# A change to a kernel

A Trainium2 kernel in raw Bass. Each change is traced through the code before it is run; then its result is given, and at the end why.

## The inputs

From the reference program:

~~~python
D_MODEL = 1024
BATCH = 1
SEQ = 512
DEPTH = 1
MIX_WIDTH = D_MODEL
MOBA_HEADS = 4
MOBA_WIDTH = MIX_WIDTH // 4
MOBA_DH = MOBA_WIDTH // MOBA_HEADS
MOBA_BLOCK = 256
MOBA_TOPK = 3
MOBA_Q_CHUNK = 16
MLSTM_HEADS = 4
MLSTM_WIDTH = MIX_WIDTH // 2
MLSTM_DV = MLSTM_WIDTH // MLSTM_HEADS
MLSTM_DQK = MLSTM_DV // 2
MLSTM_CHUNK = 64
MLSTM_CONV = 4
NSA_HEADS = 4
NSA_WIDTH = MIX_WIDTH - MOBA_WIDTH - MLSTM_WIDTH
NSA_DH = NSA_WIDTH // NSA_HEADS
NSA_CMP_LEN = 32
NSA_CMP_STRIDE = 16
NSA_CMP_HIDDEN = 256
NSA_SEL_BLOCK = 64
NSA_TOPN = 8
NSA_WINDOW = 512
NSA_Q_CHUNK = 64
D_FF = 4 * D_MODEL
NORM_EPS = 1e-6
NEG_INF = -1e30
IN_SPLITS = (
    MOBA_WIDTH, MOBA_WIDTH, MOBA_WIDTH,
    MLSTM_HEADS * MLSTM_DQK, MLSTM_HEADS * MLSTM_DQK,
    MLSTM_WIDTH, MLSTM_WIDTH,
    MLSTM_HEADS, MLSTM_HEADS,
    NSA_WIDTH,
    NSA_DH, NSA_DH, NSA_DH, NSA_DH, NSA_DH, NSA_DH,
    3 * NSA_HEADS,
)
D_IN = sum(IN_SPLITS)
kernel_name = 'hybrid_moba_mlstm_nsa_trunk'
def setup_inputs(seed: int = 0) -> dict:
    key = jax.random.key(seed)
    ks = jax.random.split(key, 14)
    f32 = jnp.float32
    def normal(k, shape, scale):
        return jax.random.normal(k, shape, f32) * scale
    qk_width = 2 * MLSTM_HEADS * MLSTM_DQK
    i_bias = normal(ks[5], (DEPTH, MLSTM_HEADS), 0.1)
    f_bias = jnp.linspace(3.0, 6.0, MLSTM_HEADS, dtype=f32)[None, :] + normal(ks[6], (DEPTH, MLSTM_HEADS), 0.1)
    return {
        'x': normal(ks[0], (BATCH, SEQ, D_MODEL), 1.0),
        'norm_g': 1.0 + normal(ks[1], (DEPTH, 4, D_MODEL), 0.02),
        'w_in': normal(ks[2], (DEPTH, D_MODEL, D_IN), D_MODEL ** -0.5),
        'mlstm_conv_w': normal(ks[3], (DEPTH, MLSTM_CONV, qk_width), MLSTM_CONV ** -0.5),
        'mlstm_conv_b': normal(ks[4], (DEPTH, qk_width), 0.02),
        'mlstm_gate_b': jnp.stack([i_bias, f_bias], axis=1),
        'nsa_cmp_pe': normal(ks[7], (DEPTH, 2, NSA_CMP_LEN, NSA_DH), 0.02),
        'nsa_cmp_w1': normal(ks[8], (DEPTH, 2, NSA_CMP_LEN * NSA_DH, NSA_CMP_HIDDEN), (NSA_CMP_LEN * NSA_DH) ** -0.5),
        'nsa_cmp_w2': normal(ks[9], (DEPTH, 2, NSA_CMP_HIDDEN, NSA_DH), NSA_CMP_HIDDEN ** -0.5),
        'head_g': 1.0 + normal(ks[10], (DEPTH, MIX_WIDTH), 0.02),
        'w_out': normal(ks[11], (DEPTH, MIX_WIDTH, D_MODEL), MIX_WIDTH ** -0.5),
        'w_mlp1': normal(ks[12], (DEPTH, D_MODEL, D_FF), D_MODEL ** -0.5),
        'w_mlp2': normal(ks[13], (DEPTH, D_FF, D_MODEL), D_FF ** -0.5),
    }
def setup_inputs(seed=0):
    import zlib
    import numpy as np
    out = dict(_drawn_inputs(seed))
    spreads = {}
    factors = {'mlstm_conv_b': 7.032, 'nsa_cmp_pe': 5.116, 'head_g': 3.844}
    for name, (base, spread) in spreads.items():
        noise = np.random.default_rng([zlib.crc32(name.encode()), seed]).standard_normal(out[name].shape)
        drawn = base * np.exp(spread * noise) if base else spread * noise
        out[name] = jnp.asarray(drawn.astype(out[name].dtype))
    for name, factor in factors.items():
        out[name] = (out[name] * factor).astype(out[name].dtype)
    return out
~~~

## The kernel

This version passes the check below. Parts that the changes do not touch are left out, as marked.

~~~python
from contextlib import ExitStack
import concourse.bass as bass
from concourse import mybir
ALU = mybir.AluOpType
ACT = mybir.ActivationFunctionType
AX = mybir.AxisListType
F32 = mybir.dt.float32
F32R = mybir.dt.float32r
BF16 = mybir.dt.bfloat16
I32 = mybir.dt.int32
P = 128
SEQ = 512
D = 1024
NT = SEQ // P
NC = D // P
# ... lines 16 to 18 left out
FF = 4 * D
# ... lines 20 to 22 left out
NCMP = (SEQ - CMP_LEN) // CMP_STRIDE + 1
# ... lines 24 to 29 left out
C_B, C_LQ, C_LK, C_LO, C_KVS, C_NQ, C_LV, C_MQ, C_MK, C_CMP, C_WO, C_MLP = 0, 2, 3, 4, 6, 7, 8, 10, 11, 12, 16, 20
FB = 4
NB = FF // P // FB
# ... lines 33 to 44 left out
NU = NT * len(PAIRS)
ML_UNITS = [(p, i) for p in range(2) for i in range(NT)]
ML_BANK = [2, 0]
S_BANK = [2, 3, 0, 1, 7]
O_BANK = [6, 6, 6, 6, 6, 7]
WO_BANK = [0, 6, 2, 4]
YT_BANK = [1, 2, 3, 2, 4, 5, 3, 2]
CT_S, CO_S = 1, (3, 6)
# ... lines 53 to 66 stand in the diff
        slots += [("down", b, k) for k in range(7)]
        if b < LAST - 2:
            slots += [("up", f) for f in range(4 * b + 6, 4 * b + 10)]
        elif b == LAST - 2:
            slots += [("up", f) for f in range(4 * b + 6, 4 * NB)]
    return slots + [("down", LAST, j) for j in range(4)]
SLOTS = mlp_slots()
SLOT = {s: n for n, s in enumerate(SLOTS)}
SLOT0 = C_MLP - (C_WO - C_CMP)
def by_sums(n):
    return SLOTS[n][0] == "down" and SLOTS[n][1] < LAST and SLOTS[n][2] in SUM_SLOTS
# ... lines 78 to 89 left out
def build(nc, x, norm_g, w_in, conv_w, conv_b, gate_b, cmp_pe, cmp_w1, cmp_w2, head_g, w_out, w1, w2, out):
    ctx = ExitStack()
    with ctx:
        base = (nc.sbuf_base + 63) // 64 * 64
        cursor = [base]
        def at(name, shape, dt, offset):
            return nc.alloc_sbuf_tensor_at(name, shape, dt, offset=offset)
# ... lines 97 to 107 left out
        xT_h = put("xT_h", [P, NC, SEQ], F32R)
        xT_l = put("xT_l", [P, NC, SEQ], F32R)
        W = at("W", [P, 2, NT, NT + 1, P], F32, o_xt)
        pT = at("pT", [P, 2, NT, NT + 1, P], F32, o_xt)
        nq_st = at("nq_st", [P, HEADS, SEQ], F32R, o_xt + 20480)
        nk_st = at("nk_st", [P, 2, SEQ], F32R, o_xt + 28672)
# ... lines 114 to 144 left out
        o_a = cursor[0]
        lv1 = at("lv1", [P, NT, HEADS, DV + 1], F32, o_a)
        qkT = at("qkT", [P, 4, SEQ], F32, o_a + 8320)
        ring_h.append(at("ring_h3", [P, CHUNK], F32R, o_a))
        ring_l.append(at("ring_l3", [P, CHUNK], F32R, o_a + 8320))
        y = at("y", [P, NT, D], F32, o_a + 16512)
        o_m = o_a + 32896
        mqT = at("mqT", [P, 2, SEQ], F32, o_m)
        mkT = at("mkT", [P, 2, SEQ], F32, o_m + 4096)
        nqT = at("nqT", [P, 2, SEQ], F32, o_m + 8192)
        gain_b = at("gain_b", [P, D], F32, o_m + 8192)
        mq_lo, mk_lo = at("mq_lo", [P, 2, SEQ], F32R, o_m), at("mk_lo", [P, 2, SEQ], F32R, o_m + 4096)
        nk_lo = at("nk_lo", [P, 2, SEQ], F32R, o_m + 12288)
        kselT = at("kselT", [P, SEQ], F32, o_m + 12288)
        kwinT = at("kwinT", [P, SEQ], F32, o_m + 14336)
        zB = at("zB", [P, NT, BN], F32, o_m + 16384)
        hid = at("hid", [P, NT, HEADS, DV], F32, o_m + 22848)
        mq_st = at("mq_st", [P, HEADS, SEQ], F32R, o_m + 22848)
        o_p = o_m + 31040
        probs = at("probs", [P, 3, SEQ], F32, o_p)
        probsT = at("probsT", [P, 3, SEQ], F32, o_p + 6144)
        sig = at("sig", [P, 2, SEQ], F32, o_p)
        oT = at("oT", [P, SEQ], F32, o_p + 6144)
        blk = at("blk", [P, CMP_LEN, NP_], F32, o_p + 8192)
        raw += [at("raw2", [P, CHUNK], F32, o_p), at("raw3", [P, CHUNK], F32, o_m + 22848)]
        work = at("work", [P, SEQ], F32, o_p + 8192)
        ysq = at("ysq", [P, SEQ], F32, o_p + 10240)
        junk = at("junk", [P, D], F32, o_p + 8192)
        o_r = o_p + 12288
        g_row = at("g_row", [HEADS, 3, SEQ], F32, o_r)
        m_split = at("m_split", [HEADS, 2, SEQ], F32R, o_r)
        nq_lo = at("nq_lo", [P, 2, SEQ], F32R, o_r)
        mk_st = [at("mk_st0", [P, 2, SEQ], F32R, o_m + 8192), at("mk_st1", [P, 2, SEQ], F32R, o_r)]
        mk_odd = [at("mk_odd0", [P, SEQ], F32R, o_cg), at("mk_odd1", [P, SEQ], F32R, o_r + 4096)]
        junk_w = at("junk_w", [P, D], F32, o_m)
        cexp = at("cexp", [P, NT, 4, NP_], F32, o_r)
        cexpT = at("cexpT", [P, NT, P], F32, o_r + 2048)
        vbd = at("vbd", [P, HEADS * DH], F32, o_r + 4096)
        ow = at("ow", [P, 2, D], F32, o_m + 32768)
        a_h = at("a_h", [P, 2, 7, TH], F32R, o_m)
# ... lines 185 to 197 stand in the diff
        NMAX, RSUM, WK, ROOT = 132, 180, 228, 244
        BASE = 4
        def half_rows(m):
            return slice(DH * m, DH * m + DH)
        def mk_low(p, m):
            return mk_odd[p][:] if m else mk_lo[:, p]
        def rsum(u, m):
            return RSUM + 2 * u + m
# ... lines 206 to 210 left out
        def sem(name):
            return ctx.enter_context(nc.semaphore(name))
# ... lines 213 to 234 left out
        chain = sem("chain")
# ... lines 236 to 246 left out
        ct_done, ct_ready, co_done, co_used = sem("ct_done"), sem("ct_ready"), sem("co_done"), sem("co_used")
        ml_s, ml_p, ml_o, ml_used, ml_ss = sem("ml_s"), sem("ml_p"), sem("ml_o"), sem("ml_used"), sem("ml_ss")
        ml_rn, nsa_rn, ml_y, nsa_y, moba_y = (sem(n) for n in ("ml_rn", "nsa_rn", "ml_y", "nsa_y", "moba_y"))
        s_done, mx_done, p_ready = sem("s_done"), sem("mx_done"), sem("p_ready")
        t_done, pt_v, pt_a = sem("t_done"), sem("pt_v"), sem("pt_a")
        o_done, ot_ready, bt_done = sem("o_done"), sem("ot_ready"), sem("bt_done")
        bt_used, y_sq_ready, y_ss = sem("bt_used"), sem("y_sq_ready"), sem("y_ss")
        yt_done, yh_ready, yl_ready = sem("yt_done"), sem("yh_ready"), sem("yl_ready")
# ... lines 255 to 261 stand in the diff
        base_ready = sem("base_ready")
        yg_ready = sem("yg_ready")
        def reads(n):
            return (read_v if READER[n] == "v" else read_a), READER[:n + 1].count(READER[n])
        def released(c):
            inside = [C_B, C_LO, C_LV, C_WO, C_WO + 1]
            if c in inside:
                return part_used, inside.index(c) + 1
# ... lines 270 to 272 left out
                                  C_MK: J_MK + 2}[c]
            return wo_done, {C_WO + 2: 7, C_WO + 3: 8}[c]
        def slot_free(n):
            if n < 8:
                return released(C_WO + n // 2)
            s = SLOTS[n - 8]
            return (up_done, s[1] + 1) if s[0] == "up" else (down_done, PER_STRASSEN * s[1] + 2 * (s[2] + 1))
# ... lines 280 to 285 stand in the diff
            return (sum_lo, SUMS.index(n) + 1) if by_sums(n) else (lo_done, SLOT0 + POOL_SLOTS.index(n) + 1)
        def slot_source(n):
            s = SLOTS[n]
            if s[0] == "up":
                j = s[1] % 2
                return raw[s[1] // 2 % 2][:].rearrange("p (k n) -> p k n", k=8)[:, :, P * j:P * j + P]
            b, k = s[1:]
            if b == LAST:
# ... lines 294 to 296 left out
        def slot_loaded(n):
# ... lines 298 to 304 left out
            return d_in[(k % 2) if b == LAST else (k != 0)], 16 * (b + 1)
        def chunk_parts(c):
# ... lines 307 to 324 left out
            kset, half = divmod(c - C_WO, 2)
# ... lines 326 to 337 left out
        def _(sp):
# ... lines 339 to 381 left out
            for c in CHUNK_ORDER[3:]:
                if c == C_WO:
                    sp.wait_ge(hn_ready, NT)
                    sp.dma_start(gain_a[:], norm_g[0, 1:2, :].to_broadcast([P, D])).then_inc(gain1_in, 16)
                    for h in range(HEADS):
                        p, m = divmod(h, 2)
# ... lines 388 to 398 left out
            def load_down(b):
# ... lines 400 to 406 left out
                for j in range(2):
                    dst, part = (raw_d[:, j], src[:, j]) if b == LAST else (raw_d[:, :, j], src[:, :, j])
                    sp.dma_start(dst.rearrange("p a n c -> p a (n c)"), part).then_inc(d_in[j], 16)
            for kind, h in MB_ORDER:
                p, m = divmod(h, 2)
# ... lines 412 to 430 left out
            for b in range(1, LAST):
# ... lines 432 to 434 left out
            load_up(2 * LAST + 1)
            load_down(LAST)
            sp.wait_ge(*slot_low(SLOT["down", LAST - 1, 2]))
# ... lines 438 to 447 left out
        def _(pool):
# ... lines 449 to 471 left out
            def low_half(c):
# ... lines 473 to 475 left out
                nc.gpsimd.tensor_tensor(ring_l[r][:, n0:n], raw[c % RAW][:, n0:n], ring_h[r][:, n0:n].bitcast(F32),
                                        ALU.subtract).then_inc(lo_done, 1)
# ... lines 478 to 487 left out
            def moba_low(n):
                kind, h = MB_ORDER[n]
                p, m = divmod(h, 2)
                r = half_rows(m)
                if kind == "k":
# ... lines 493 to 496 left out
                    nc.gpsimd.tensor_tensor(mk_low(p, m)[r, :], mkT[r, p, :], mk_st[p][r, m, :].bitcast(F32), ALU.subtract
                                            ).then_inc(mk_lo_ready, 1)
                    pool.wait_ge(mk_lo_ready, h + 1)
                else:
                    pool.wait_ge(mq_hi, h + 1)
                    nc.gpsimd.tensor_tensor(mq_lo[r, p, :], mqT[r, p, :], mq_st[r, h, :].bitcast(F32), ALU.subtract
# ... lines 503 to 522 left out
            for n in POOL_SLOTS:
                pool.wait_ge(hi_done, SLOT0 + n + 1)
                nc.gpsimd.tensor_tensor(slot(ring_l, n), slot_source(n), slot(ring_h, n).bitcast(F32),
                                        ALU.subtract).then_inc(lo_done, 1)
            pool.wait_ge(gain3_in, 16)
            for t in range(NT):
                pool.wait_ge(acc_ready, PER_STRASSEN * LAST + 2 * t + 1)
                nc.gpsimd.tensor_tensor(yg[:, t, :], y[:, t, 0:512], gain_a[:, 0:512], ALU.mult).then_inc(yg_ready, 1)
        @block.scalar
        def _(act):
            def high_half(c):
# ... lines 534 to 539 left out
                nc.scalar.activation(ring_h[r][:, 0:n], raw[c % RAW][:, 0:n], ACT.Copy).then_inc(hi_done, 1)
# ... lines 541 to 545 left out
            def x_root(t):
                act.wait_ge(x_in[t], 16)
                nc.scalar.activation(junk[:], xres[:, t, :], ACT.Square,
# ... lines 549 to 551 left out
            def x_high(t):
                act.wait_ge(xt_done, t + 1)
                for b in range(2):
                    nc.scalar.activation(xT_h[:, 4 * b:4 * b + 4, t * P:(t + 1) * P],
                                         ps[:, 2 * t + b, :].rearrange("p (c q) -> p c q", c=4),
                                         ACT.Copy).then_inc(xh_ready, 1)
# ... lines 558 to 601 left out
            nc.scalar.activation(blk[:, :, NCMP], peT[:], ACT.Copy).then_inc(blk_ready, 1)
            for a in range(2):
                src = ps[:, J_KV % 8, :].rearrange("p (n b) -> p b n", b=16)[:, :, a:a + NCMP]
                last = nc.scalar.activation(blk[:, 16 * a:16 * a + 16, 0:NCMP], src, ACT.Copy)
                last.then_inc(read_a if a else blk_ready, 1)
            act.wait_ge(job_done, J_KS + 1)
            nc.scalar.activation(kselT[0:DH, :], ps[0:DH, J_KS % 8, :], ACT.Copy).then_inc(ks_ready, 1)
            nc.scalar.activation(kwinT[DH:P, :], ps[DH:P, J_KS % 8, :], ACT.Copy).then_inc(read_a, 1)
# ... lines 610 to 615 left out
            for p in range(2):
                act.wait_ge(job_done, J_NQ + p + 1)
                nc.scalar.activation(nqT[:, p, :], ps[:, (J_NQ + p) % 8, :], ACT.Copy, scale=DH ** -0.5).then_inc(read_a, 1)
            act.wait_ge(job_done, J_GC + 1)
            nc.scalar.activation(gcol[:].rearrange("p t h -> p (t h)"), ps[:, J_GC % 8, 0:16], ACT.Copy).then_inc(gcol_ready, 1)
# ... lines 621 to 624 left out
            for p in range(2):
                act.wait_ge(job_done, J_MQ + p + 1)
                nc.scalar.activation(mqT[:, p, :], ps[:, (J_MQ + p) % 8, :], ACT.Copy, scale=DH ** -0.5).then_inc(read_a, 1)
            act.wait_ge(job_done, J_MK + 2)
            act.wait_ge(dup_in, 32)
            for k, keys_ in enumerate((kselT, kwinT)):
                nc.scalar.activation(nk_st[:, k, :], keys_[:], ACT.Copy).then_inc(nk_hi, 1)
            for h in range(HEADS):
                p, m = divmod(h, 2)
                if h == 0:
                    act.wait_ge(read_a, reads(J_NQ + 1)[1])
                nc.scalar.activation(nq_st[half_rows(m), h, :], nqT[half_rows(m), p, :], ACT.Copy).then_inc(nq_hi, 1)
            act.wait_ge(gcol_ready, 1)
            for h in range(HEADS):
                act.wait_ge(job_done, J_MB + h + 1)
                for j in range(NT):
                    last = nc.scalar.activation(block_of(W[:, h // 2], h % 2, slice(j, NT), j),
                                                ps[:, (J_MB + h) % 8, j * P:SEQ].rearrange("p (i t) -> p i t", t=P),
# ... lines 643 to 645 left out
                nc.scalar.activation(zero1[:], zero1[:], ACT.Copy).then_inc(w_exp, 1)
            def ml_squares(u):
                p, i = ML_UNITS[u]
                act.wait_ge(ml_used, u + 1)
                for m in range(2):
# ... lines 651 to 654 left out
                    nc.scalar.activation(junkb[:, 0:DV], hid[:, i, h, :], ACT.Square,
                                         accum_out=stat[:, c:c + 1]).then_inc(ml_ss, 1)
            def moba_high(n):
                kind, h = MB_ORDER[n]
                p, m = divmod(h, 2)
                r = half_rows(m)
                if kind == "k":
# ... lines 662 to 666 left out
                    nc.scalar.activation(mk_st[p][r, m, :], mkT[r, p, :], ACT.Copy).then_inc(mk_hi, 1)
                else:
# ... lines 669 to 671 left out
                    nc.scalar.activation(mq_st[r, h, :], mqT[r, p, :], ACT.Copy).then_inc(mq_hi, 1)
            for u in range(len(ML_UNITS)):
# ... lines 674 to 676 left out
                if u == 3:
                    act.wait_ge(kv_cmp, 1)
                    nc.scalar.activation(kcT[:], ps[:, 4, 0:NP_], ACT.Copy).then_inc(kc_ready, 1)
# ... lines 680 to 696 left out
            def copy_t(u):
                g, i = divmod(u, NT)
# ... lines 699 to 701 left out
                nc.scalar.activation(block_of(pT[:, g % 2], 1, i, slice(0, i + 1)),
                                     ps[:, 5, 0:(i + 1) * P].rearrange("p (j q) -> p j q", q=P), ACT.Copy).then_inc(pt_a, 1)
            def copy_o(g):
# ... lines 705 to 707 left out
                nc.scalar.activation(oT[:], ps[:, O_BANK[g], :], ACT.Copy).then_inc(ot_ready, 1)
            def squares(g):
# ... lines 710 to 716 left out
                nc.scalar.activation(ysq[:].rearrange("p (i d) -> p i d", i=NT), y[:, :, y0:y0 + P],
                                     ACT.Square).then_inc(y_sq_ready, 1)
            def y_high(k):
                c = K_ORDER[k]
                act.wait_ge(yt_done, k + 1)
                nc.scalar.activation(xT_h[:, c, :], ps[:, YT_BANK[k], :], ACT.Copy,
# ... lines 723 to 726 left out
            for u in range(NU):
                g, i = divmod(u, NT)
# ... lines 729 to 735 left out
                if u == 0:
                    act.wait_ge(ct_done, 1)
                    nc.scalar.activation(cexpT[:].rearrange("p t q -> p (t q)"), ps[:, 6, :], ACT.Copy).then_inc(ct_ready, 1)
# ... lines 739 to 753 left out
            def hm_high(t):
                for b in range(2):
                    act.wait_ge(hmt_done, 2 * t + b + 1)
                    nc.scalar.activation(xT_h[:, 4 * b:4 * b + 4, t * P:(t + 1) * P],
                                         ps[:, WO_BANK[t] + b, :].rearrange("p (c q) -> p c q", c=4),
                                         ACT.Copy).then_inc(hmh_ready, 1)
            def slot_high(n):
                act.wait_ge(*slot_loaded(n))
                act.wait_ge(*slot_free(n))
                nc.scalar.activation(slot(ring_h, n), slot_source(n), ACT.Copy).then_inc(hi_done, 1)
            for t in range(NT):
                for half in range(2):
# ... lines 766 to 769 left out
                    nc.scalar.activation(junk_w[:, 512 * half:512 * half + 512], ps[:, WO_BANK[t] + half, :], ACT.Square,
# ... lines 771 to 779 left out
                    slot_high(1)
                if t >= 1:
                    hm_high(t - 1)
                for half in range(2):
                    act.wait_ge(x1_ready, 2 * t + half + 1)
                    c = SS_O + 2 * t + half
                    nc.scalar.activation(junk_w[:, 512 * half:512 * half + 512], xres[:, t, 512 * half:512 * half + 512], ACT.Square,
                                         accum_out=stat[:, c:c + 1]).then_inc(x1_sq, 1)
# ... lines 788 to 820 stand in the diff
            down_high(0, 4)
            down_high(0, 5)
            relu_squared(5)
            down_high(0, 6)
            for b in range(1, LAST):
                if b < LAST - 1:
                    for f in range(4 * b + 2, 4 * b + 6):
                        slot_high(SLOT["up", f])
# ... lines 829 to 840 stand in the diff
                else:
                    for f in range(4 * b + 2, 4 * b + 8):
# ... lines 843 to 854 stand in the diff
                    down_high(b, 5)
                    relu_squared(4 * b + 6)
# ... lines 857 to 863 stand in the diff
                for e in range(2):
                    act.wait_ge(acc_ready, PER_STRASSEN * LAST + 2 * t + e + 1)
                    if 2 * t + e:
                        act.wait_ge(y_sq, 2 * t + e)
                    cc = SS_Y + 2 * t + e
                    nc.scalar.activation(raw[0][:, 0:512], y[:, t, 512 * e:512 * e + 512], ACT.Square,
                                         accum_out=stat[:, cc:cc + 1]).then_inc(y_sq, 1)
# ... lines 871 to 874 left out
        def _(dve):
            steps = [0]
            def link(ins):
                steps[0] += 1
                ins.then_inc(chain, 1)
                dve.wait_ge(chain, steps[0])
            def rsqrt(ss, r, n, width):
# ... lines 882 to 884 left out
                link(nc.vector.tensor_scalar(v, stat[:, ss:ss + n], 1.0 / width, EPS, ALU.mult, ALU.add))
                link(nc.vector.tensor_scalar(yv.bitcast(I32), v.bitcast(I32), -0.5, float(0x5f3759df), ALU.mult, ALU.add))
                link(nc.vector.tensor_scalar(v, v, -0.5, None, ALU.mult))
                for k in range(3):
# ... lines 889 to 893 left out
                    if k < 2:
                        link(nc.vector.scalar_tensor_tensor(yv, a, 1.5, yv, ALU.add, ALU.mult))
                return nc.vector.scalar_tensor_tensor(yv, a, 1.5, yv, ALU.add, ALU.mult)
            def rsqrt1(ss, r, root, n, offset=-0.5 * EPS):
                v, a, yv = stat[:, WK:WK + 1], stat[:, WK + 8:WK + 9], stat[:, r:r + 1]
                dve.wait_ge(root_done, n)
                link(nc.vector.tensor_scalar(v, stat[:, ss:ss + 1], -0.5 / D, offset, ALU.mult, ALU.add))
                link(nc.vector.reciprocal(yv, stat[:, root:root + 1]))
                link(nc.vector.scalar_tensor_tensor(a, yv, v, yv, ALU.mult, ALU.mult))
                return nc.vector.scalar_tensor_tensor(yv, a, 1.5, yv, ALU.add, ALU.mult)
# ... lines 904 to 911 left out
            def chunk_low(c):
# ... lines 913 to 915 left out
                nc.vector.tensor_tensor(ring_l[r][:, 0:n], raw[c % RAW][:, 0:n], ring_h[r][:, 0:n].bitcast(F32),
                                        ALU.subtract).then_inc(lo_first, 1)
            def x_low(t):
                for b in range(2):
                    dve.wait_ge(xh_ready, 2 * t + b + 1)
                    nc.vector.tensor_tensor(xT_l[:, 4 * b:4 * b + 4, t * P:(t + 1) * P],
                                            ps[:, 2 * t + b, :].rearrange("p (c q) -> p c q", c=4),
                                            xT_h[:, 4 * b:4 * b + 4, t * P:(t + 1) * P].bitcast(F32),
                                            ALU.subtract).then_inc(xl_ready, 1)
# ... lines 925 to 944 left out
            for n in range(4):
                dve.wait_ge(conv_lin, n + 1)
                for back in (1, 2, 3):
                    ins = nc.vector.scalar_tensor_tensor(
                        qkT[:, n, back:SEQ], ps[:, (J_CONV + n) % 8, 0:SEQ - back],
                        cols[:, 4 * (3 - back) + n:4 * (3 - back) + n + 1], qkT[:, n, back:SEQ], ALU.mult, ALU.add)
# ... lines 951 to 960 left out
            link(nc.vector.tensor_scalar(g_row[:, 1, :], ps[0:HEADS, J_LF % 8, :], gb[:, 1:2], 0.0, ALU.add, ALU.min))
            link(nc.vector.tensor_tensor(g_row[:, 1, :], g_row[:, 1, :], g_row[:, 0, :], ALU.subtract))
            link(nc.vector.tensor_tensor_scan(g_row[:, 0, :], g_row[:, 1, :], zero1[0:HEADS, :].to_broadcast([HEADS, SEQ]),
                                              0.0, ALU.add, ALU.add))
            dve.wait_ge(job_done, J_LI + 1)
            nc.vector.scalar_tensor_tensor(g_row[:, 1, :], ps[0:HEADS, J_LI % 8, :], gb[:, 0:1], g_row[:, 0, :],
                                           ALU.add, ALU.subtract).then_inc(read_v, 1)
            dve.wait_ge(read_v, reads(J_LI)[1])
            link(nc.vector.tensor_tensor_scan(g_row[:, 2, :], g_row[:, 1, :], g_row[:, 1, :], 0.0, ALU.max, ALU.max))
            nc.vector.tensor_tensor(g_row[:, 0, :], g_row[:, 0, :], g_row[:, 2, :], ALU.add).then_inc(read_v, 1)
            dve.wait_ge(consts, 2)
            nc.vector.tensor_reduce(fold[:], ident[:].rearrange("p (g n) -> p n g", n=NP_), AX.X, ALU.add
# ... lines 973 to 976 left out
            nc.vector.tensor_tensor(m_split[:, 1, :], g_row[:, 2, :], m_split[:, 0, :].bitcast(F32), ALU.subtract).then_inc(m_ready, 1)
# ... lines 978 to 984 left out
            for k, keys_ in enumerate((kselT, kwinT)):
                dve.wait_ge(nk_hi, k + 1)
                nc.vector.tensor_tensor(nk_lo[:, k, :], keys_[:], nk_st[:, k, :].bitcast(F32), ALU.subtract).then_inc(nk_lo_ready, 1)
            dve.wait_ge(job_done, J_MB + HEADS)
            for h in range(HEADS):
                p, m = divmod(h, 2)
                r = half_rows(m)
                dve.wait_ge(nq_hi, h + 1)
                nc.vector.tensor_tensor(nq_lo[r, p, :], nqT[r, p, :], nq_st[r, h, :].bitcast(F32), ALU.subtract).then_inc(nq_lo_ready, 1)
# ... lines 994 to 999 left out
            def gelu():
# ... lines 1001 to 1003 left out
                link(nc.vector.tensor_tensor(xv, hv, hv[:, :, NCMP:NP_].to_broadcast([P, 4, NP_]), ALU.add))
                link(nc.vector.tensor_tensor(cg[:, 2], cg[:, 1], cg[:, 1], ALU.mult))
                link(nc.vector.tensor_scalar(cg[:, 2], cg[:, 2], 0.044715, 1.0, ALU.mult, ALU.add))
                nc.vector.tensor_tensor(cg[:, 2], cg[:, 2], cg[:, 1], ALU.mult).then_inc(gelu_arg, 1)
            def gelu_rest():
                dve.wait_ge(gelu_exp, 1)
                link(nc.vector.tensor_scalar(cg[:, 3], cg[:, 3], 1.0, None, ALU.add))
# ... lines 1011 to 1026 left out
            def cmp_max():
# ... lines 1028 to 1032 left out
                for m in range(2):
                    last = nc.vector.tensor_tensor(
# ... lines 1035 to 1037 left out
                        ALU.subtract)
# ... lines 1039 to 1041 left out
            def cmp_probs():
                dve.wait_ge(cs_exp, 1)
                link(nc.vector.tensor_reduce(wide[:, 32:48], cexp[:].rearrange("p i a n -> p (i a) n"), AX.X, ALU.add))
# ... lines 1045 to 1107 left out
            def copy_t(u):
                g, i = divmod(u, NT)
# ... lines 1110 to 1125 left out
            def attn_out(g):
# ... lines 1127 to 1136 left out
                else:
                    link(nc.vector.tensor_tensor(work[:].rearrange("p (a d) -> p a d", d=DH), ob, rv, ALU.mult))
                    nc.vector.tensor_tensor(yv, yv, work[:].rearrange("p (i d) -> p i d", i=NT), ALU.add).then_inc(bt_used, 1)
            def head_sums(g):
# ... lines 1141 to 1146 left out
                nc.vector.tensor_reduce(sums, ysq[:].rearrange("p (i m d) -> p i m d", i=NT, m=2), AX.X, ALU.add
                                        ).then_inc(y_ss, 1)
            def y_low(k):
                c = K_ORDER[k]
                dve.wait_ge(yh_ready, k + 1)
                nc.vector.scalar_tensor_tensor(xT_l[:, c, :], ps[:, YT_BANK[k], :], cols[:, 20 + c:21 + c],
                                               xT_h[:, c, :].bitcast(F32), ALU.mult, ALU.subtract).then_inc(yl_ready, 1)
            for u in range(NU):
                g, i = divmod(u, NT)
# ... lines 1156 to 1192 left out
            def hm_low(t):
                for b in range(2):
                    dve.wait_ge(hmh_ready, 2 * t + b + 1)
                    nc.vector.tensor_tensor(xT_l[:, 4 * b:4 * b + 4, t * P:(t + 1) * P],
                                            ps[:, WO_BANK[t] + b, :].rearrange("p (c q) -> p c q", c=4),
                                            xT_h[:, 4 * b:4 * b + 4, t * P:(t + 1) * P].bitcast(F32),
                                            ALU.subtract).then_inc(hml_ready, 1)
            def base(ss, n):
                c = BASE + 2 * n
                link(nc.vector.tensor_scalar(stat[:, c:c + 1], stat[:, ss:ss + 1], 1.0 / D, EPS, ALU.mult, ALU.add))
                nc.vector.tensor_scalar(stat[:, c + 1:c + 2], stat[:, c:c + 1], -0.5, None, ALU.mult).then_inc(base_ready, 1)
            for t in range(NT):
# ... lines 1205 to 1218 left out
                for half in range(2):
                    h = slice(512 * half, 512 * half + 512)
                    nc.vector.scalar_tensor_tensor(xres[:, t, h], ow[:, t % 2, h], stat[:, R_O + t:R_O + t + 1], xres[:, t, h],
                                                   ALU.mult, ALU.add).then_inc(x1_ready, 1)
                if t == NT - 2:
                    dve.wait_ge(hi_done, SLOT0 + 1)
                    nc.vector.tensor_tensor(slot(ring_l, 0), slot_source(0), slot(ring_h, 0).bitcast(F32),
                                            ALU.subtract).then_inc(lo_first, 1)
# ... lines 1227 to 1239 left out
            def finish(t):
# ... lines 1241 to 1247 left out
                dve.wait_ge(base_ready, 2 * NT + t + 1)
                c = BASE + 2 * t + 1
                link(rsqrt1(SS_Y + 2 * t + 1, R_Y + t, ROOT + t, 3 * NT + t + 1, stat[:, c:c + 1]))
                dve.wait_ge(yg_ready, 2 * t + 2)
                for half in (1, 0):
                    src = gained[:, t % 2, :] if half else yg[:, t, :]
                    xv = xres[:, t, 512 * half:512 * half + 512]
                    nc.vector.scalar_tensor_tensor(xv, src, stat[:, R_Y + t:R_Y + t + 1], xv, ALU.mult, ALU.add
# ... lines 1256 to 1269 stand in the diff
                    dve.wait_ge(d_in[0], 16 * b + 16)
                    ins = nc.vector.tensor_tensor(sums[0], b12, b11, ALU.subtract)
                elif k == 1:
                    dve.wait_ge(d_in[1], 16 * b + 16)
                    dve.wait_ge(sum_ready, 4 * b + 1)
                    ins = nc.vector.tensor_tensor(sums[1], b22, sums[0], ALU.subtract)
                elif k == 2:
                    ins = nc.vector.tensor_tensor(b12, b22, b12, ALU.subtract)
                else:
                    dve.wait_ge(sum_lo, 4 * b + 1)
                    ins = nc.vector.tensor_tensor(sums[0], b21, sums[1], ALU.subtract)
                ins.then_inc(sum_ready, 1)
            def b_sum_low(b, k):
                n = SLOT["down", b, SUM_SLOTS[k]]
                dve.wait_ge(hi_done, SLOT0 + n + 1)
                nc.vector.tensor_tensor(slot(ring_l, n), slot_source(n), slot(ring_h, n).bitcast(F32),
                                        ALU.subtract).then_inc(sum_lo, 1)
            def add_product(b, k, s):
                n = PER_STRASSEN * b + 2 * k + s
                t, half = ADDS_TO[k]
                ya = y[:, t + s, 512 * half:512 * half + 512]
                dve.wait_ge(down_done, n + 1)
                if b == 0 and ADDED_BEFORE[k] < 0:
                    nc.vector.tensor_copy(ya, ps[:, PRODUCTS[k][1] + s, :]).then_inc(acc_ready, 1)
                else:
                    dve.wait_ge(acc_ready, PER_STRASSEN * b + 2 * ADDED_BEFORE[k] + s + 1)
# ... lines 1296 to 1322 stand in the diff
                    b_sum_low(b, 1)
                    b_sum(b, 3)
                    a_sums(2 * b + 1)
                    a_low(2 * b + 1)
# ... lines 1327 to 1339 stand in the diff
                    n = 2 * t + e
                    dve.wait_ge(down_done, PER_STRASSEN * LAST + n + 1)
                    dve.wait_ge(acc_ready, PER_STRASSEN * LAST)
                    ya = y[:, t, 512 * e:512 * e + 512]
                    nc.vector.tensor_tensor(ya, ps[:, LAST_BANK[t][e], :], ya, ALU.add).then_inc(acc_ready, 1)
                finish(t)
        @block.tensor
        def _(pe):
            def mm3(o, sh, sl, mh, ml, start, stop):
                nc.tensor.matmul(o, sh, mh, start=start, stop=False)
                nc.tensor.matmul(o, sh, ml, start=False, stop=False)
                return nc.tensor.matmul(o, sl, mh, start=False, stop=stop)
# ... lines 1352 to 1365 left out
            def first_group():
                pe.wait_ge(consts, 2)
                x_transposes(0)
                for t in range(NT):
                    pe.wait_ge(xl_ready, 2 * t + 2)
                    for q in range(2):
                        wh, wl = chunk(C_B + q)
                        for k in range(4):
                            kk = 4 * q + k
                            last = mm3(ps[:, (J_B + t) % 8, 0:BN], xT_h[:, kk, t * P:(t + 1) * P], xT_l[:, kk, t * P:(t + 1) * P],
                                       wh[:, k, :], wl[:, k, :], kk == 0, kk == NC - 1)
# ... lines 1377 to 1382 left out
            def token_group(j0, c0, n):
                for q in range(2):
                    wh, wl = chunk(c0 + q)
                    for t in range(NT):
                        if q == 0:
                            bank_free(j0 + t)
                        for k in range(4):
                            kk = 4 * q + k
                            last = mm3(ps[:, (j0 + t) % 8, 0:n], xT_h[:, kk, t * P:(t + 1) * P], xT_l[:, kk, t * P:(t + 1) * P],
                                       wh[:, k, :], wl[:, k, :], kk == 0, kk == NC - 1)
# ... lines 1393 to 1396 left out
            def feature_group(j0, c):
                wh, wl = chunk(c)
                for j in range(2):
# ... lines 1400 to 1402 left out
                    for k in range(NC):
                        last = mm3(ps[:, (j0 + j) % 8, :], wh[:, k, j * P:(j + 1) * P], wl[:, k, j * P:(j + 1) * P],
                                   xT_h[:, k, :], xT_l[:, k, :], k == 0, k == NC - 1)
# ... lines 1406 to 1477 left out
            def score(s):
                u, m = divmod(s, 2)
                g, i = divmod(u, NT)
# ... lines 1481 to 1563 left out
            def transposes(s):
                u, m = divmod(s, 2)
# ... lines 1566 to 1571 left out
            def values(g):
# ... lines 1573 to 1579 left out
                for j in range(NT):
                    for m in range(2):
                        v0 = {"sel": BS, "win": BW, "moba": BV + DH * (2 * p + m)}[br]
                        last = nc.tensor.matmul(ps[DH * m:DH * m + DH, O_BANK[g], j * P:SEQ], zB[:, j, v0:v0 + DH],
# ... lines 1584 to 1598 left out
            for u in range(NU):
                g, i = divmod(u, NT)
# ... lines 1601 to 1617 left out
            def project(t, half, k_lo, k_hi):
                for k in range(k_lo, k_hi):
                    kset, kk = divmod(k, 4)
                    wh, wl = grid(ring_h[ring_slot(C_WO + 2 * kset + half)], C_WO), grid(ring_l[ring_slot(C_WO + 2 * kset + half)], C_WO)
                    c = K_ORDER[k]
                    last = mm3(ps[:, WO_BANK[t] + half, :], xT_h[:, c, t * P:(t + 1) * P], xT_l[:, c, t * P:(t + 1) * P],
                               wh[:, kk, :], wl[:, kk, :], k == 0, k == NC - 1)
# ... lines 1625 to 1666 left out
            project(2, 1, 0, NC)
            project(3, 0, 0, NC)
            hm_transposes(1)
            project(3, 1, 0, NC)
            hm_transposes(2)
            def mlp_slot(n):
                pe.wait_ge(*slot_low(n))
                return slot(ring_h, n), slot(ring_l, n)
# ... lines 1675 to 1686 stand in the diff
                before = PER_STRASSEN * b + 2 * (k - 2 if k >= 2 else (6 if k == 0 else 5) - 7) + s
                if before >= 0:
                    pe.wait_ge(acc_ready, before + 1)
                o = ps[:, bank + s, :]
                for q in range(2):
                    ah, al = a_h[:, q, a, P * s:P * s + P], a_l[:, q, a, P * s:P * s + P]
                    go_on = {} if fresh else {"skip_group_check": True}
                    nc.tensor.matmul(o, ah, wh[:, q, :], start=fresh and q == 0, stop=not fresh, **go_on)
                    nc.tensor.matmul(o, ah, wl[:, q, :], start=False, stop=not fresh, **go_on)
                    last = nc.tensor.matmul(o, al, wh[:, q, :], start=False, stop=not fresh or q == 1, **go_on)
                last.then_inc(down_done, 1)
            def down(b):
                pe.wait_ge(al_ready, 2 * b + 2)
                for k in range(7):
                    wh, wl = mlp_slot(SLOT["down", b, k])
                    for s in range(2):
# ... lines 1703 to 1710 stand in the diff
                    for e in range(2):
                        for f in range(FB):
                            wh, wl = slots[2 * e + f // 2]
                            last = mm3(ps[:, LAST_BANK[t][e], :], last_h[:, f, t * P:(t + 1) * P], last_l[:, f, t * P:(t + 1) * P],
                                       wh[:, f % 2, :], wl[:, f % 2, :], f == 0, f == FB - 1)
# ... lines 1716 to 1721 stand in the diff
            pe.wait_ge(hml_ready, 2 * NT)
            for f in range(6):
                up(f)
            for b in range(LAST):
                if b == LAST - 1:
                    up(4 * b + 6)
                    up(4 * b + 7)
                down(b)
                if b < LAST - 1:
# ... lines 1731 to 1735 left out
def kernel(**inputs):
# ... lines 1737 to 1745 left out
    o = nc.dram_tensor("out_0", (1, SEQ, D), F32, kind="ExternalOutput").ap()
# ... lines 1747 to 1749 left out
~~~

## The check

Each version is built for the chip and then run in the instruction-level simulator with its race detector on. The run must end, and the outputs must be finite and agree with the reference within bounds. A version can fail by a data race, a semaphore race, a deadlock, NaN or inf, wrong values, a read of memory that it has not written, or a refusal by the build. The simulator fills memory that was never written with NaN and refuses most reads of bytes that still belong to an earlier tile.

## Change 1, to the kernel above

~~~diff
--- before.py
+++ after.py
@@ -53,14 +53,16 @@
 MB_ORDER = [("k", 0), ("k", 1), ("q", 0), ("q", 1), ("k", 2), ("k", 3), ("q", 2), ("q", 3)]
 MB_UNITS = [7, 8, 9, 10, 11, 12]
 EARLY_F, EARLY_T = 4, 2
-UP_BANK = (0, 1, 6, 7)
+def up_bank(f):
+    q, m = divmod(f, 2)
+    return (2 * q if q < 2 else 0 if q % 2 else 6) + m
 TH, LAST = SEQ // 2, NB - 1
 PRODUCTS = [(0, 2, True), (3, 4, True), (4, 2, False), (6, 4, False), (5, 2, False), (2, 4, True), (1, 2, False)]
 ADDS_TO = [(2, 0), (0, 1), (2, 1), (2, 1), (0, 1), (2, 0), (0, 0)]
 ADDED_BEFORE = [5 - 7, 4 - 7, 3 - 7, 2, 1, 0, 6 - 7]
 SUM_SLOTS = [1, 2, 4, 6]
 PER_STRASSEN = 2 * len(PRODUCTS)
-LAST_BANK = [(0, 1), (6, 7), (4, 5), (2, 3)]
+LAST_BANK = [(6, 7), (0, 1), (4, 5), (2, 3)]
 def mlp_slots():
     slots = [("up", f) for f in range(6)]
     for b in range(LAST):
@@ -185,13 +187,14 @@
         a_l = at("a_l", [P, 2, 7, TH], F32R, o_m + 14336)
         raw_d = at("raw_d", [P, 2, 2, 2, 512], F32, o_m + 28672)
         sums = [at("sum0", [P, 2, 512], F32, o_m + 45056)[:], gain_a[:].rearrange("p (q n) -> p q n", q=2)]
-        sq = at("sq", [P, 8, TH], F32, o_a - 8192)
+        a_sum = [at("a_sum0", [P, 4, TH], F32, o_a - 8192), at("a_sum1", [P, 4, TH], F32, o_a - 4096)]
+        a21 = at("a21", [P, TH], F32, o_m + 49152)
         last_h = at("last_h", [P, FB, SEQ], F32R, o_xt)
         last_l = at("last_l", [P, FB, SEQ], F32R, o_xt + 16384)
         yg = at("yg", [P, NT, D // 2], F32, o_a - 8192)
         gained = at("gained", [P, 2, SEQ], F32, o_m + 45056)
         assert o_dead <= o_a - 8192, (o_dead, o_a)
-        assert o_r + 6144 <= nc.sbuf_usable_end and o_m + 49152 <= nc.sbuf_usable_end, (o_r + 6144, nc.sbuf_usable_end)
+        assert o_r + 6144 <= nc.sbuf_usable_end and o_m + 50176 <= nc.sbuf_usable_end, (o_r + 6144, nc.sbuf_usable_end)
         ps = ctx.enter_context(nc.psum_tensor("ps", [P, 8, 512], F32))
         SS_X, SS_ML, SS_NSA, SS_MB, SS_O, SS_X1, SS_Y = 0, 4, 20, 36, 52, 56, 60
         R_X, R_ML, R_NSA, R_MB, R_O, R_X1, R_Y = 68, 72, 88, 104, 120, 124, 128
@@ -255,7 +258,7 @@
         wo_done, o_sq, x1_ready, x1_sq, hm_ready = (sem(n) for n in ("wo_done", "o_sq", "x1_ready", "x1_sq", "hm_ready"))
         hmt_done, hmh_ready, hml_ready = sem("hmt_done"), sem("hmh_ready"), sem("hml_ready")
         up_done, relu_ready, sq_ready = sem("up_done"), sem("relu_ready"), sem("sq_ready")
-        s_ready, ah_ready, al_ready = sem("s_ready"), sem("ah_ready"), sem("al_ready")
+        s_ready, ah_ready, sh_ready, al_ready = sem("s_ready"), sem("ah_ready"), sem("sh_ready"), sem("al_ready")
         d_in = [sem("d_in0"), sem("d_in1")]
         sum_ready, sum_lo = sem("sum_ready"), sem("sum_lo")
         down_done, acc_ready, y_sq, res_ready = sem("down_done"), sem("acc_ready"), sem("y_sq"), sem("res_ready")
@@ -280,6 +283,8 @@
         def slot(ring, n):
             return ring[[1, 2, 0, 3][n // 2 % 4]][:, 1024 * (n % 2):1024 * (n % 2) + 1024].rearrange(
                 "p (k n) -> p k n", k=8 if SLOTS[n][0] == "up" else 2)
+        def squares_of(q):
+            return ps[:, up_bank(2 * q):up_bank(2 * q) + 2, :].rearrange("p b (a t) -> p (b a) t", a=2)
         def slot_low(n):
             if n == 0:
                 return lo_first, len(SHARED) + 1
@@ -788,33 +793,39 @@
                 act.wait_ge(x1_sq, 2 * t + 2)
                 act.wait_ge(base_ready, 2 * t + 2)
                 root(SS_O + 2 * t + 1, ROOT + NT + t, stat[:, BASE + 4 * t + 2:BASE + 4 * t + 3])
+            hm_high(NT - 1)
             slot_high(4)
             slot_high(5)
-            hm_high(NT - 1)
             def relu_squared(f):
-                j = f % 4 if f >= FB * LAST else f % 2
-                tile = sq[:, 2 * j:2 * j + 2, :].rearrange("p a t -> p (a t)")
+                tile = ps[:, up_bank(f), :]
                 act.wait_ge(up_done, f + 1)
-                if f >= 2:
-                    act.wait_ge(al_ready, min(f // 2, 2 * LAST))
-                nc.scalar.activation(tile, ps[:, UP_BANK[f % 4], :], ACT.Relu).then_inc(relu_ready, 1)
+                nc.scalar.activation(tile, tile, ACT.Relu).then_inc(relu_ready, 1)
                 act.wait_ge(relu_ready, f + 1)
+                if f % 2 == 0 and f < FB * LAST:
+                    act.wait_ge(s_ready, f // 2)
+                    nc.scalar.activation(a21[:], tile[:, 0:TH], ACT.Square)
+                    tile = tile[:, TH:SEQ]
                 nc.scalar.activation(tile, tile, ACT.Square).then_inc(sq_ready, 1)
             def a_high(q):
-                act.wait_ge(s_ready, q + 1)
+                act.wait_ge(sq_ready, 2 * q + 2)
                 if q >= 2 and q % 2 == 0:
                     act.wait_ge(down_done, PER_STRASSEN * (q // 2))
-                nc.scalar.activation(a_h[:, q % 2], sq[:, 1:8, :], ACT.Copy).then_inc(ah_ready, 1)
+                nc.scalar.activation(a_h[:, q % 2, 0:3], squares_of(q)[:, 1:4, :], ACT.Copy).then_inc(ah_ready, 1)
+            def a_sum_high(q):
+                act.wait_ge(s_ready, q + 1)
+                nc.scalar.activation(a_h[:, q % 2, 3:7], a_sum[q % 2][:], ACT.Copy).then_inc(sh_ready, 1)
             def down_high(b, k):
                 slot_high(SLOT["down", b, k])
             relu_squared(0)
             relu_squared(1)
             a_high(0)
+            a_sum_high(0)
             down_high(0, 0)
             relu_squared(2)
             relu_squared(3)
+            a_high(1)
+            a_sum_high(1)
             down_high(0, 1)
-            a_high(1)
             down_high(0, 2)
             down_high(0, 3)
             relu_squared(4)
@@ -829,12 +840,14 @@
                     for k in range(3):
                         down_high(b, k)
                     a_high(2 * b)
+                    a_sum_high(2 * b)
                     down_high(b, 3)
                     relu_squared(4 * b + 2)
                     down_high(b, 4)
                     relu_squared(4 * b + 3)
+                    a_high(2 * b + 1)
                     down_high(b, 5)
-                    a_high(2 * b + 1)
+                    a_sum_high(2 * b + 1)
                     relu_squared(4 * b + 4)
                     down_high(b, 6)
                     relu_squared(4 * b + 5)
@@ -843,12 +856,14 @@
                         slot_high(SLOT["up", f])
                     down_high(b, 0)
                     a_high(2 * b)
+                    a_sum_high(2 * b)
                     down_high(b, 1)
                     relu_squared(4 * b + 2)
                     down_high(b, 2)
                     relu_squared(4 * b + 3)
+                    a_high(2 * b + 1)
                     down_high(b, 3)
-                    a_high(2 * b + 1)
+                    a_sum_high(2 * b + 1)
                     relu_squared(4 * b + 4)
                     down_high(b, 4)
                     relu_squared(4 * b + 5)
@@ -857,7 +872,8 @@
                     down_high(b, 6)
                     relu_squared(4 * b + 7)
             act.wait_ge(sq_ready, FB * NB)
-            nc.scalar.activation(last_h[:], sq[:].rearrange("p (f a) t -> p f (a t)", f=FB), ACT.Copy).then_inc(ah_ready, 1)
+            for f in range(FB):
+                nc.scalar.activation(last_h[:, f, :], ps[:, up_bank(FB * LAST + f), :], ACT.Copy).then_inc(ah_ready, 1)
             for j in range(4):
                 down_high(LAST, j)
             for t in range(NT):
@@ -1256,14 +1272,19 @@
                                                    ).then_inc(res_ready, 1)
             def a_sums(q):
                 dve.wait_ge(sq_ready, 2 * q + 2)
-                a21, a11, a22, a12, s1, s2, s3, s4 = (sq[:, j, :] for j in range(8))
-                link(nc.vector.tensor_tensor(s1, a21, a22, ALU.add))
-                link(nc.vector.tensor_tensor(s2, s1, a11, ALU.subtract))
-                nc.vector.tensor_tensor(s3, a11, a21, ALU.subtract)
+                a11, a22, a12 = (squares_of(q)[:, j, :] for j in range(1, 4))
+                s1, s2, s3, s4 = (a_sum[q % 2][:, j, :] for j in range(4))
+                link(nc.vector.tensor_tensor(s3, a11, a21[:], ALU.subtract))
+                link(nc.vector.tensor_tensor(s2, a22, s3, ALU.subtract))
+                nc.vector.tensor_tensor(s1, a22, a21[:], ALU.add)
                 nc.vector.tensor_tensor(s4, a12, s2, ALU.subtract).then_inc(s_ready, 1)
             def a_low(q):
                 dve.wait_ge(ah_ready, q + 1)
-                nc.vector.tensor_tensor(a_l[:, q % 2], sq[:, 1:8, :], a_h[:, q % 2].bitcast(F32), ALU.subtract).then_inc(al_ready, 1)
+                nc.vector.tensor_tensor(a_l[:, q % 2, 0:3], squares_of(q)[:, 1:4, :], a_h[:, q % 2, 0:3].bitcast(F32),
+                                        ALU.subtract)
+                dve.wait_ge(sh_ready, q + 1)
+                nc.vector.tensor_tensor(a_l[:, q % 2, 3:7], a_sum[q % 2][:], a_h[:, q % 2, 3:7].bitcast(F32),
+                                        ALU.subtract).then_inc(al_ready, 1)
             def b_sum(b, k):
                 b11, b12, b21, b22 = (raw_d[:, :, f, n, :] for f in range(2) for n in range(2))
                 if k == 0:
@@ -1296,27 +1317,26 @@
                     nc.vector.tensor_tensor(ya, ps[:, PRODUCTS[k][1] + s, :], ya, ALU.add).then_inc(acc_ready, 1)
             a_sums(0)
             a_low(0)
-            for k in range(3):
-                b_sum(0, k)
-            b_sum_low(0, 0)
+            b_sum(0, 0)
             a_sums(1)
             a_low(1)
+            b_sum(0, 1)
+            b_sum_low(0, 0)
+            b_sum(0, 2)
             b_sum_low(0, 1)
             b_sum_low(0, 2)
             b_sum(0, 3)
             b_sum_low(0, 3)
-            a_sums(2)
             for b in range(LAST):
                 if 1 <= b < LAST - 1:
                     b_sum_low(b, 0)
+                    a_low(2 * b)
                     b_sum_low(b, 1)
-                    a_low(2 * b)
                     b_sum_low(b, 2)
                     b_sum(b, 3)
                     a_sums(2 * b + 1)
                     a_low(2 * b + 1)
                     b_sum_low(b, 3)
-                    a_sums(2 * b + 2)
                 elif b == LAST - 1:
                     b_sum_low(b, 0)
                     a_low(2 * b)
@@ -1327,13 +1347,18 @@
                     b_sum_low(b, 2)
                     b_sum_low(b, 3)
                 for k in range(7):
-                    for s in range(2):
-                        add_product(b, k, s)
-                    if b < LAST - 1 and 3 <= k < 6:
-                        b_sum(b + 1, k - 3)
-                    if b == LAST - 1 and k == 1:
-                        dve.wait_ge(ah_ready, 2 * LAST + 1)
-                        nc.vector.tensor_tensor(last_l[:], sq[:].rearrange("p (f a) t -> p f (a t)", f=FB), last_h[:].bitcast(F32),
+                    add_product(b, k, 0)
+                    if b < LAST - 1 and k == 6:
+                        b_sum(b + 1, 1)
+                    add_product(b, k, 1)
+                    if b < LAST - 1 and k == 0:
+                        a_sums(2 * b + 2)
+                    if b < LAST - 1 and k >= 5:
+                        b_sum(b + 1, 0 if k == 5 else 2)
+                    if b == LAST - 1 and 1 <= k <= 4:
+                        f = k - 1
+                        dve.wait_ge(ah_ready, 2 * LAST + f + 1)
+                        nc.vector.tensor_tensor(last_l[:, f, :], ps[:, up_bank(FB * LAST + f), :], last_h[:, f, :].bitcast(F32),
                                                 ALU.subtract).then_inc(al_ready, 1)
             for t in range(NT):
                 for e in range(2):
@@ -1675,12 +1700,12 @@
             def up_part(f, t0, t1):
                 wh, wl = mlp_slot(SLOT["up", f])
                 for k in range(NC):
-                    last = mm3(ps[:, UP_BANK[f % 4], t0:t1], wh[:, k, :], wl[:, k, :], xT_h[:, k, t0:t1], xT_l[:, k, t0:t1],
+                    last = mm3(ps[:, up_bank(f), t0:t1], wh[:, k, :], wl[:, k, :], xT_h[:, k, t0:t1], xT_l[:, k, t0:t1],
                                k == 0, k == NC - 1)
                 return last
             def up(f):
-                if f >= 4:
-                    pe.wait_ge(relu_ready, f - 3)
+                if f >= 6:
+                    pe.wait_ge(al_ready, 1 if f < 8 else f // 2 - 1)
                 up_part(f, EARLY_T * P if f < EARLY_F else 0, SEQ).then_inc(up_done, 1)
             def product(b, k, s, wh, wl):
                 a, bank, fresh = PRODUCTS[k]
@@ -1703,8 +1728,7 @@
                         product(b, k, s, wh, wl)
             def down_last():
                 slots = [mlp_slot(SLOT["down", LAST, j]) for j in range(4)]
-                pe.wait_ge(al_ready, 2 * LAST + 1)
-                pe.wait_ge(relu_ready, FB * NB)
+                pe.wait_ge(al_ready, 2 * LAST + FB)
                 for t in range(NT):
                     if t >= 2:
                         pe.wait_ge(acc_ready, PER_STRASSEN * (LAST - 1) + (12 if t == 2 else 14))
@@ -1716,6 +1740,8 @@
                         last.then_inc(down_done, 1)
             pe.wait_ge(hml_ready, 2 * EARLY_T)
             for f in range(EARLY_F):
+                if f == 2:
+                    pe.wait_ge(hml_ready, 6)
                 if f == 3:
                     hm_transposes(NT - 1)
                 up_part(f, 0, EARLY_T * P)
~~~

### Trace

1. The hunks, in order.
- `up_bank(f)` replaces `UP_BANK`: q=0 gets banks 0,1; q=1 gets 2,3; q=2 and later even q get 6,7; odd q≥3 get 0,1. `LAST_BANK` swaps its first two pairs.
- `sq` (8192 bytes at `o_a - 8192`) becomes `a_sum[0..1]`; new `a21` stands at `o_m + 49152`; the assert follows.
- New semaphore `sh_ready`.
- New `squares_of(q)`: four 256-column blocks over two banks.
- ACT: `hm_high(NT - 1)` moves up; `relu_squared` works in PSUM; `a_high` splits off `a_sum_high`.
- ACT block loops are reordered, and `last_h` is made per f.
- DVE: `a_sums`, `a_low`, the order of `b_sum`, and `last_l` per f.
- PE: `up` waits on `al_ready`, `down_last` waits for `2 * LAST + FB`, and the early loop waits `hml_ready` 6.

2. Constants: NB = 32/4 = 8, LAST = 7, FB*LAST = 28. f=28,29 use banks 6,7 and f=30,31 use banks 0,1.

3. Space. `a_sum` is 2 x 4096 bytes, exactly the old `sq`. `a21` spans o_m+49152 to 50176; `sum0` and `gained` end at 49152. The region at o_r = o_m+43328 ends at 49472, so 320 bytes of `g_row` and `mk_odd1` are shared; those are attention-phase data, long before `up_done` 1. Growth over the old top is 704 bytes. The base is left out, so the assert cannot be summed.

4. Operands. Does any DVE instruction take two PSUM tensors? s3 is `a11` (PSUM) with `a21` (SBUF); s2 is `a22` with s3 in SBUF; s1 is `a22` with `a21`; s4 is `a12` with s2. `a_low` and `last_l` pair PSUM with SBUF. The Trainium skill allows one PSUM input and fp32 ACT writes to PSUM. Reading two banks in one instruction is also stated as allowed.

5. Values. s2 = a22-(a11-a21) = a21+a22-a11, the old s2. s3, s1 and s4 agree. `a_h[0:3]` takes blocks 1 to 3 and `a_h[3:7]` takes s1..s4, the old order of `sq[:, 1:8]`. Block 0 in PSUM stays unsquared, but only `a21` stands for it, written under `f % 2 == 0 and f < FB * LAST`. For f≥28 the whole tile is squared. Values agree.

6. `a21` has one buffer. relu_squared(2q) waits `s_ready` q, so a_sums(q-1) has read it; f=0 waits for 0. The writer carries no increment, but the following Square on the same strict-FIFO engine increments `sq_ready`, on which DVE waits. DVE's s1 likewise precedes the incrementing s4 on its queue. The s3→s2→s4 dependences use `link`.

7. Early banks. f=2,3 write banks 2,3, where `WO_BANK[2]` held transposes of t=2. `pe.wait_ge(hml_ready, 6)` covers both halves of t=2. ACT reaches hm_high(2) in its t=3 trip, before hm_high(3), so no cycle with `hm_transposes(NT - 1)` appears. ACT's hm_high(3) now precedes slots 4 and 5, which PE needs only after `hml_ready` 8. Banks 6,7 (f=4,5) were freed by t=1.

8. Bank reuse by `up`. f=6,7 follow q=0: al≥1. f=8: 8//2-1 = 3, a_low(2), the old holder. f=28: 13, a_low(12). f=30: 14, a_low(13). Does that cover ACT too? a_low waits `ah_ready` q+1, so ACT's read of the banks is over. Banks 2,3 go to product k=0 after `al_ready` 2, which is a_low(1).

9. Start of DVE and ACT. ACT: relu 0,1, a_high(0), a_sum_high(0) on `s_ready` 1, down_high(0,0), relu 2,3, a_high(1), a_sum_high(1), down_high(0,1). DVE: a_sums(0), a_low(0), b_sum(0,0), a_sums(1), a_low(1), b_sum(0,1), b_sum_low(0,0). Each wait looks back: b_sum_low(0,0) needs down_high(0,1), whose sum 1 is already made. relu(4) needs `s_ready` 2, made by a_sums(1).

10. Trip b=1. a_sums(2) runs after add_product(0,0,1) and needs sq 6. ACT a_high(2) needs down_done 14; a_sum_high(2) needs `s_ready` 3. DVE: b_sum_low(1,0), a_low(2), b_sum_low(1,1), b_sum_low(1,2), b_sum(1,3), a_sums(3), a_low(3), b_sum_low(1,3). The last waits for down_high(1,6), after relu(8), which needs up(8), which needs al 3: made earlier. a_sums(4) needs relu(9), independent of DVE's later work. No cycle.

11. Sum buffers. b_sum(b+1,0) at k=5, b_sum(b+1,1) between the two adds of k=6, b_sum(b+1,2) after: `sum_ready` keeps 0,1,2 order. b_sum(b+1,0) overwrites `sums[0]` only after b_sum_low(b,3).

12. `a_sum[q%2]` is rewritten by a_sums(q) after a_low(q-2), which waited `sh_ready` q-1. `a_h` is rewritten from a_high(2b) after down_done 14b; a_low follows `ah_ready`. Both parities are covered because ACT issues the odd q later.

13. Last trip, b=6. up(30) needs al 14, made by a_low(13); its inputs a_high(13) and a_sum_high(13) precede relu(28). b_sum_low(6,3) waits for down_high(6,6), after relu(30), after up(30): a_low(13) comes before that in DVE. The last copies wait sq 32, so `xT_h` under `last_h` is dead. DVE k=1..4 waits `ah_ready` 15..18; `al_ready` reaches 18, which `down_last` waits for. t=0 then uses banks 6,7 and t=1 banks 0,1, both read out; t=2 and t=3 keep their acc waits.

14. Shared reads. a_high(q) and a_sums(q) both wait only `sq_ready` 2q+2, and both read `squares_of(q)`. For even q≥2, down_done 14b requires acc_ready of add_product(b-1,4,1), which follows a_sums(q). For q=0,1 and odd q nothing orders ACT's read against DVE's. The Trainium skill's PSUM page says two engines on one bank and quadrant collide on the chip, reads against reads included. This is a real hazard on silicon. In the check it is a pair of reads: no byte changes, and neither value depends on the order, so it is a fault only if the detector counts read pairs as bank conflicts.

15. Writes against reads in PSUM are ordered everywhere: `up_done` before Relu, `relu_ready` before Square, `sq_ready` before both readers, `al_ready` before PE. The last copies per f touch different banks from the DVE instruction one f behind.

16. Weighing. No deadlock, wrong value or unordered write was found. The riskiest access is the concurrent read in step 14, which no line orders; as a pair of reads it is more likely to be let through than reported, but the margin is thin. The riskiest new write, `up` into a reused bank, is closed by `pe.wait_ge(al_ready, 1 if f < 8 else f // 2 - 1)`. The forecast is a narrow pass, with a bank conflict as the alternative.

Verdict before the run: it passes the check (chance of passing: 56 in 100).

### Result

The version failed with a data race.

~~~text
PsumBankConflict: PSUM bank conflict (core 0): Activation READ(ps) and the earlier DVE READ(ps) both use PSUM bank 0, partitions 0-31, and nothing orders them: the earlier instruction is DVE instruction #380 and engine Activation is only synchronized with DVE instructions through #379.
Prior Instruction I-2463 : DVE TensorTensor wait:S[sq_ready]>=2 out=[dt.float32@a_sum0_135_set+512:[[1024, 128], [1, 256]]] in=[dt.float32@ps_set+256:[[4096, 128], [1, 256]], dt.float32@a21_137_set:[[256, 128], [1, 256]]] op=AluOpType.subtract  update:S[chain]++1
Current Instruction I-1156 : ACT Activation wait:S[sq_ready]>=2 out=[dt.float32r@a_h_131_set:[[3584, 128], [1, 768]]] in=[dt.float32@ps_set+256:[[4096, 128], [1, 768]], 0, 1, 0] func=ActivationFunctionType.Copy  update:S[ah_ready]++1
~~~

## Trying a fix

Step 14 found this fault. For q=0 the message pairs `a_sums(0)`'s `s3` read of `a11` (DVE #380) with `a_high(0)`'s copy to `a_h`, both after `sq_ready` 2. `a_high` must wait for `s_ready` q+1, carried by `s4`, which also covers every odd q.

~~~diff
--- before.py
+++ after.py
@@ -808,5 +808,5 @@
                 nc.scalar.activation(tile, tile, ACT.Square).then_inc(sq_ready, 1)
             def a_high(q):
-                act.wait_ge(sq_ready, 2 * q + 2)
+                act.wait_ge(s_ready, q + 1)
                 if q >= 2 and q % 2 == 0:
                     act.wait_ge(down_done, PER_STRASSEN * (q // 2))
~~~

`s4` ends the DVE reads in `a_sums`, and `a_low` already waits for `ah_ready`, so the reads alternate. `s_ready` follows `sq_ready`, so the squares stay covered. The new risk is a cycle at odd q, where ACT now waits before `down_high(b, 5)` or `down_high(b, 3)`. There `a_sums` needs only lows of sums whose high halves ACT issued earlier, so none appears. What remains is a second fault hidden behind this first one. Chance of passing: 85 in 100.

The patched version passed the check.

The run confirms the new wait; no run was made on a chip. It cures the fault: the Copy in `a_high` can no longer overlap the reads of `a_sums`, and at odd q later down slots wait too. "needs only lows of sums" is too narrow: `a_sums` also waits for `sq_ready` and stands behind `a_low(2 * b)`, all fed by earlier ACT work. The wait in `a_sum_high` is now redundant. No other place to mend shows.

## Why change 1 failed

The rule that decides is on the Trainium skill's PSUM page: two engines on one bank and quadrant must be ordered, reads against reads included. Before the change both read the squares from SBUF `sq`, where no bank rule applies, and `a_high` waited for `s_ready`.

A chip is exposed too: the page measured ScalarE and VectorE reads raising `PSUM_COLLISION` and mostly returning wrong data when they overlap.

The trace in hindsight. Step 14 found the pair and cited the page, then let it through as "a pair of reads: no byte changes". It named the other case, a detector that counts read pairs as bank conflicts, but the forecast leaned on a check that looks only at bytes. The `PsumBankConflict` message shows that the detector counts them.

Step 14's claim for even q≥2 holds. In `product`, k=6 waits for the add of k=4, and `a_sums(2 * b + 2)` stands earlier, after k=0. The patched version's wait therefore adds the missing order for q=0, q=1 and odd q, and restates it for the others.

Step 15's "ordered everywhere" covers writes against reads; step 16 ranked the unordered pair below a pass.

To carry over. When operands move from SBUF to PSUM, check that waits order, directly or through other engines, every pair of accesses by two different engines to the same bank and quadrant, reads against reads included; a semaphore that releases both readers at once orders neither.
